# A change to a kernel

A Trainium2 kernel in raw Bass. Each change is traced through the code before it is run; then its result is given, and at the end why.

## The inputs

From the reference program:

~~~python
D_MODEL = 2048
BATCH = 1
SEQ = 256
DEPTH = 1
HEAD_DIM = 64
SWA_HEADS = 16
SWA_KV_HEADS = 2
SWA_WINDOW = 128
DSA_HEADS = 8
DSA_KV_RANK = 128
IDX_HEADS = 8
IDX_DIM = 64
DSA_TOPK_MAX = 256
QBLOCK = 128
RET_HEADS = 8
RET_CHUNK = 128
A_WIDTH = SWA_HEADS * HEAD_DIM
B_WIDTH = DSA_HEADS * HEAD_DIM
C_WIDTH = RET_HEADS * HEAD_DIM
MIX_WIDTH = A_WIDTH + B_WIDTH + C_WIDTH
MIX_COLS = (
    A_WIDTH, SWA_KV_HEADS * HEAD_DIM, SWA_KV_HEADS * HEAD_DIM,
    B_WIDTH, DSA_KV_RANK, IDX_HEADS * IDX_DIM, IDX_DIM, IDX_HEADS,
    C_WIDTH, C_WIDTH, C_WIDTH, C_WIDTH,
)
MIX_IN_WIDTH = sum(MIX_COLS)
MIX_SPLITS = [int(v) for v in np.cumsum(MIX_COLS)[:-1]]
D_FF = 5504
N_MOD = 9
EPS = 1e-6
kernel_name = "hymba_style_swa_dsa_retention_macaron"
_drawn_inputs = setup_inputs
def setup_inputs(seed: int = 0) -> dict:
    key = jax.random.key(seed)
    ks = jax.random.split(key, 17)
    f32 = jnp.float32
    nrm = lambda k, shp, sc: jax.random.normal(k, shp, f32) * sc
    return {
        "x": nrm(ks[0], (BATCH, SEQ, D_MODEL), 1.0),
        "c": nrm(ks[1], (BATCH, D_MODEL), 1.0),
        "ada_w": nrm(ks[2], (DEPTH, D_MODEL, N_MOD * D_MODEL), 0.5 * D_MODEL ** -0.5),
        "ada_b": nrm(ks[3], (DEPTH, N_MOD * D_MODEL), 0.01),
        "norm_g": 1.0 + nrm(ks[4], (DEPTH, 6, D_MODEL), 0.05),
        "ffn1_w_in": nrm(ks[5], (DEPTH, D_MODEL, 2 * D_FF), D_MODEL ** -0.5),
        "ffn1_w_out": nrm(ks[6], (DEPTH, D_FF, D_MODEL), D_FF ** -0.5),
        "ffn2_w_in": nrm(ks[7], (DEPTH, D_MODEL, 2 * D_FF), D_MODEL ** -0.5),
        "ffn2_w_out": nrm(ks[8], (DEPTH, D_FF, D_MODEL), D_FF ** -0.5),
        "mix_w_in": nrm(ks[9], (DEPTH, D_MODEL, MIX_IN_WIDTH), D_MODEL ** -0.5),
        "mix_w_out": nrm(ks[10], (DEPTH, MIX_WIDTH, D_MODEL), MIX_WIDTH ** -0.5),
        "swa_sinks": nrm(ks[11], (DEPTH, SWA_HEADS), 1.0),
        "dsa_kv_norm": 1.0 + nrm(ks[12], (DEPTH, DSA_KV_RANK), 0.05),
        "dsa_w_uk": nrm(ks[13], (DEPTH, DSA_KV_RANK, DSA_HEADS, HEAD_DIM), DSA_KV_RANK ** -0.5),
        "dsa_w_uv": nrm(ks[14], (DEPTH, DSA_KV_RANK, DSA_HEADS, HEAD_DIM), DSA_KV_RANK ** -0.5),
        "ret_norm": 1.0 + nrm(ks[15], (DEPTH, C_WIDTH), 0.05),
    }
def setup_inputs(seed=0):
    import zlib
    import numpy as np
    out = dict(_drawn_inputs(seed))
    spreads = {}
    factors = {}
    for name, (base, spread) in spreads.items():
        noise = np.random.default_rng([zlib.crc32(name.encode()), seed]).standard_normal(out[name].shape)
        drawn = base * np.exp(spread * noise) if base else spread * noise
        out[name] = __import__('jax').numpy.asarray(drawn.astype(out[name].dtype))
    for name, factor in factors.items():
        out[name] = (out[name] * factor).astype(out[name].dtype)
    return out
~~~

## The kernel

This version passes the check below. Parts that the changes do not touch are left out, as marked.

~~~python
from contextlib import ExitStack
import numpy as np
import concourse.bass as bass
from concourse import mybir
ALU = mybir.AluOpType
ACT = mybir.ActivationFunctionType
F32 = mybir.dt.float32
F32R = mybir.dt.float32r
AX_X = mybir.AxisListType.X
P = 128
SEQ, D, DFF = 256, 2048, 5504
TILES = SEQ // P
KD = D // P
NB = 512
HD = 64
A_HEADS, A_KV, B_HEADS, C_HEADS = 16, 2, 8, 8
KV_RANK = 128
EPS = 1e-6
BIG = 1e30
COLS = (A_HEADS * HD, A_KV * HD, A_KV * HD, B_HEADS * HD, KV_RANK, B_HEADS * HD, HD, B_HEADS,
        C_HEADS * HD, C_HEADS * HD, C_HEADS * HD, C_HEADS * HD)
AQ, AK, AV, BQ, BKV, BIQ, BIK, BIW, CQ, CK, CV, CG = [sum(COLS[:i]) for i in range(len(COLS))]
MIX_IN = sum(COLS)
TOPK = min(256, SEQ // 4)
FBLOCKS = -(-DFF // NB)
TAIL = DFF - (FBLOCKS - 1) * NB
LOOP = 8
PBLOCKS = -(-MIX_IN // NB)
PTAIL = MIX_IN - (PBLOCKS - 1) * NB
FFN_GROUPS = 3 * FBLOCKS
G_FFN = (0, FFN_GROUPS + PBLOCKS + 4)
G_IN = FFN_GROUPS
G_OUT = G_IN + PBLOCKS
Y_FFN = (0, 4 * FBLOCKS + 16)
Y_OUT = 4 * FBLOCKS
PRE_USES = 8
STRIPS = 4
OPENING = 3
ADA_PRE = 32
ADA_FFN = (ADA_PRE, ADA_PRE + 64 + 32)
ADA_IN = ADA_PRE + 64
MODS_PRE = ((0, 1), (1, 2))
MODS_FFN = (((2, 1), (3, 2), (4, 3), (5, 0)), ((8, 3),))
MODS_IN = ((6, 1), (7, 2))
def need(eng, sem, value):
    if isinstance(value, int) and value <= 0:
        return
    eng.wait_ge(sem, value)
def build(nc, x_in, c_in, ada_w, ada_b, norm_g, f1_in, f1_out, f2_in, f2_out, m_in, m_out, sinks_in,
          kvn_in, uk_in, uv_in, rn_in, consts, out):
    ctx = ExitStack()
    with ctx:
        def sb(name, shape, dt=F32):
            return ctx.enter_context(nc.sbuf_tensor(name, shape, dt))
        def sem(name):
            return ctx.enter_context(nc.semaphore(name))
# ... lines 57 to 65 left out
        def ada_raw_slot(s):
            return ada_raw[:, s, :]
# ... lines 68 to 78 left out
        assert 3 * D + TILES * MIX_IN <= 4 * D + work_w
        ident = sb("ident", [P, P])
        ones = sb("ones", [P, P])
        dist_a = sb("dist_a", [P, 3 * P])
# ... lines 83 to 131 left out
        ps_g = ctx.enter_context(nc.psum_tensor("ps_g", [P, 2, NB], F32))
        ps_u = ctx.enter_context(nc.psum_tensor("ps_u", [P, 2, NB], F32))
        ps_t = ctx.enter_context(nc.psum_tensor("ps_t", [P, 2, NB], F32))
        ps_y = ctx.enter_context(nc.psum_tensor("ps_y", [P, 2, NB], F32))
        banks = [q[:, i, :] for q in (ps_g, ps_u, ps_t, ps_y) for i in range(2)]
        w_landed = [sem(f"w_landed{s}") for s in range(4)]
        ada_landed = [sem(f"ada_landed{s}") for s in range(4)]
# ... lines 139 to 161 left out
        s_done, s_biased, e_done, p_ready = sem("s_done"), sem("s_biased"), sem("e_done"), sem("p_ready")
        pt_done, pt_copied, pv_done = sem("pt_done"), sem("pt_copied"), sem("pv_done")
        ol_copied, o_hi_done, o_lo_done = sem("ol_copied"), sem("o_hi_done"), sem("o_lo_done")
        r_done, r_decayed, ro_copied = sem("r_done"), sem("r_decayed"), sem("ro_copied")
# ... lines 166 to 173 left out
        def cols_of(a):
            return lambda t: proj[:, t, a:a + P]
        TP = [((cols_of(AQ + 2 * P * b), cols_of(AQ + 2 * P * b + P)), qT_a[:, 2 * b:2 * b + 2, :]) for b in range(4)]
# ... lines 177 to 180 left out
        TP_AB = len(TP)
        TP += [((cols_of(CQ + 2 * P * b), cols_of(CQ + 2 * P * b + P)), cqT[:, 2 * b:2 * b + 2, :]) for b in range(2)]
        TP += [((cols_of(CK + 2 * P * b), cols_of(CK + 2 * P * b + P)), ckT[:, 2 * b:2 * b + 2, :]) for b in range(2)]
        HEADS = A_HEADS + B_HEADS
        STEPS = HEADS + 7
        def pair_step(q):
            return 2 * q + (5 if q < A_HEADS // 2 else 7)
        slope = [2.0 ** (-8.0 * (i + 1) / A_HEADS) for i in range(A_HEADS)]
        slope += [2.0 ** (-8.0 * (i + 1) / B_HEADS) for i in range(B_HEADS)]
        def ada_after_lo(n, total, a):
            return (a + 1) * total // n - 1
        def ada_after_w(n, total, a):
            return min(a * total // n + 1, total - 1)
        block = ctx.enter_context(nc.Block())
        @block.sync
        def _(sp):
            def load_group(g, src_of, hooks=None, first=0):
                for s in range(4):
                    dst, src = src_of(s)
                    sp.wait_ge(lo_done, 8 * g - 8 + 2 * s + 2)
                    sp.dma_start(dst, src).then_inc(w_landed[s], 16)
                    if hooks:
                        hooks(first + s)
            def in_cols(view, col, width):
                return lambda s: (w_raw[:, s, :, 0:width], view[:, 4 * s:4 * s + 4, bass.ds(col, width)])
            def out_rows(view, chunk, chunks):
                return lambda s: (w_raw[:, s, 0:chunks, :], view[:, bass.ds(chunk, chunks), s * NB:(s + 1) * NB])
            def ada_hook(mods, base, i, weights):
                n = 2 * len(mods)
                def hook(at):
                    for a in range(n):
                        if ada_after_w(n, weights, a) != at:
                            continue
                        kk, m = divmod(a, len(mods))
                        count = base + n * i + a
                        sp.wait_ge(ada_done, count - 1)
                        sp.dma_start(ada_raw[:, a % 2, :],
                                     ada_v[bass.ds(2 * i + kk, 1), :, mods[m][0] * D:(mods[m][0] + 1) * D]
                                     .rearrange("k p n -> p (k n)")).then_inc(ada_landed[a % 2], 16)
# ... lines 220 to 225 left out
                def hidden(j, g, width, hooks):
                    load_group(g, in_cols(win, j * NB, width), hooks, 0)
                    load_group(g + 1, in_cols(win, j * NB + DFF, width), hooks, 4)
                    load_group(g + 2, out_rows(wout, (j - 1) * 4, 4), hooks, 8)
# ... lines 230 to 239 left out
            def load_gpost(n, ada_count):
                sp.wait_ge(ada_done, ada_count)
                sp.dma_start(ada_raw[:, 0, :], norm_g[0, 2 * n + 1:2 * n + 2, :].broadcast_to((P, D))).then_inc(gpost_landed, 16)
# ... lines 243 to 246 left out
            def first_modulation(s):
                for a in range(8):
                    kg, m = divmod(a, 2)
                    count = 8 * s + a
                    need(sp, ada_done, count - 3)
                    sp.dma_start(first_slots[a % 4].rearrange("p (k n) -> p k n", n=NB),
                                 ada_w[0].rearrange("(k p) n -> p k n", p=P)[:, 4 * kg:4 * kg + 4, m * D + s * NB:m * D + (s + 1) * NB]
                                 ).then_inc(ada_landed[a % 4], 16)
            first_modulation(0)
            for s in range(STRIPS):
                if s + 1 < STRIPS:
                    first_modulation(s + 1)
                for b, col in enumerate((0, DFF, NB)):
                    q = OPENING * s + b
                    need(sp, lo_done, 2 * (q - 4) + 2)
                    sp.dma_start(w_raw[:, q % 4], win_v[0][:, 4 * s:4 * s + 4, col:col + NB]).then_inc(w_landed[q % 4], 16)
            ffn_loads(0)
            load_gpost(0, ADA_IN)
            def pair(i, g, hooks):
                load_group(g, in_cols(min_v, 2 * NB * i, NB), hooks, 0)
                load_group(g + 1, in_cols(min_v, 2 * NB * i + NB, NB), hooks, 4)
            def in_hook(i):
                def hook(at):
                    for a in range(8):
                        if ada_after_w(8, 8, a) != at:
                            continue
                        kk, m = divmod(a, 2)
                        sp.wait_ge(ada_done, ADA_IN + 8 * i + a - 1)
                        sp.dma_start(ada_raw[:, a % 2, :],
                                     ada_v[bass.ds(4 * i + kk, 1), :, MODS_IN[m][0] * D:(MODS_IN[m][0] + 1) * D]
                                     .rearrange("k p n -> p (k n)")).then_inc(ada_landed[a % 2], 16)
                return hook
            def first_hook(at):
                if at == 1:
                    sp.wait_ge(gates_ready, 1)
                    sp.wait_ge(modcol_done, 6)
                in_hook(0)(at)
# ... lines 284 to 309 left out
            def start_acc(mod, pos):
                nc.gpsimd.memset(acc[:, pos, :], 0.0).then_inc(acc_zero, 1)
                count[0] += 1
                pool.wait_ge(acc_zero, count[0])
                pool.dma_start(acc[0:1, pos, :], ada_b[0:1, mod * D:(mod + 1) * D]).then_inc(bias_landed, 16)
                pool.wait_ge(bias_landed, 16 * count[0])
            powers = [0]
            def power(lo, hi):
                powers[0] += 1
                pool.wait_ge(var_ready, powers[0])
                nc.gpsimd.tensor_tensor(rstd[:, lo:hi], ss[:, lo:hi], neghalf[:, 0:hi - lo], ALU.pow).then_inc(rstd_ready, 1)
# ... lines 321 to 346 left out
        def _(act):
            act.dma_start(ident[:, :], consts[:, 0:128]).then_inc(ident_landed, 16)
            act.dma_start(x_sb[:, :, :], x_in[0].rearrange("(t p) d -> p t d", p=P)).then_inc(x_landed, 16)
            act.dma_start(dist_a[:, :], consts[:, 128:512]).then_inc(const_landed, 16)
# ... lines 351 to 353 left out
            act.wait_ge(small_done, 1)
            nc.scalar.activation(gpre[:, :, :], ps_y[:, 0, 0:3 * KD].rearrange("p (n k) -> p n k", k=KD), ACT.Copy)
            nc.scalar.activation(bias1[:, :, :], ps_y[:, 0, 4 * KD:6 * KD].rearrange("p (n k) -> p n k", k=KD), ACT.Copy)
            nc.scalar.activation(cond[:, :], ps_y[:, 0, 3 * KD:4 * KD], ACT.Silu).then_inc(cond_ready, 1)
            chain = [0]
            def link(ins):
                chain[0] += 1
                ins.then_inc(act_chain, 1)
                act.wait_ge(act_chain, chain[0])
            def hi_group(g, chunks, width, hooks=None, units=range(8)):
                for u in units:
                    s, hf = divmod(u, 2)
                    if hf == 0:
                        act.wait_ge(w_landed[s], 16 + 16 * g)
                    n = min(2, chunks - 2 * hf)
                    need(act, pe_used, 8 * g + u - 3)
                    nc.scalar.activation(w_hi[:, u % 4, 0:n, 0:width],
                                         w_raw[:, s, 2 * hf:2 * hf + n, 0:width], ACT.Copy).then_inc(hi_done, 1)
                    for h in (hooks or {}).get(u, ()):
                        h()
            def silu_of(j, g, width):
                def f():
                    act.wait_ge(pe_used, 8 * g + 8)
                    need(act, h_done, j)
                    nc.scalar.activation(silu[:, :, 0:width], ps_g[:, :, 0:width], ACT.Silu).then_inc(silu_done, 1)
                return f
            def ht_hi(j, chunks):
                def f():
                    act.wait_ge(ht_done, j + 1)
                    nc.scalar.activation(hT_hi[:, 0:chunks, :],
                                         ps_t[:, :, :].rearrange("p b (c n) -> p (b c) n", n=SEQ)[:, 0:chunks, :],
                                         ACT.Copy).then_inc(ht_hi_done, 1)
                return f
# ... lines 387 to 391 left out
                def hidden(j, g, width):
                    hi_group(g, 4, width)
                    hi_group(g + 1, 4, width, {2: [silu_of(j0 + j, g, width)], 3: [ht_hi(j0 + j - 1, 4)]})
                    hi_group(g + 2, 4, NB)
                if f == 0:
                    def silu_1():
                        act.wait_ge(h_done, 1)
                        act.wait_ge(pe_used, 2 * OPENING * STRIPS)
                        nc.scalar.activation(silu[:, :, :], ps_t[:, :, :], ACT.Silu).then_inc(silu_done, 1)
# ... lines 401 to 408 left out
            def y_squares(n, y0):
                for b in range(4):
                    act.wait_ge(y_added, y0 + b + 1)
                    if b >= 2:
                        act.wait_ge(ysq_done, 4 * n + b - 1)
                    for t in range(TILES):
                        ins = nc.scalar.activation(junk[:, (2 * b + t) % 4 * NB:((2 * b + t) % 4 + 1) * NB],
                                                   yacc[:, t, b * NB:(b + 1) * NB], ACT.Square, accum_out=ssy[:, t, b:b + 1])
                    ins.then_inc(ysq_done, 1)
            def x_squares(n):
                for t in range(TILES):
                    if n == 0:
                        act.wait_ge(x_landed, 16)
                    else:
                        act.wait_ge(x_new, TILES * (n - 1) + t + 1)
                        act.wait_ge(ysq_done, 4 * n)
                    nc.scalar.activation(junk, x_sb[:, t, :], ACT.Square, accum_out=ss[:, 2 + t:3 + t]).then_inc(xsq_done, 1)
                    act.wait_ge(xsq_done, 2 * n + t + 1)
            def row_scale(n):
                act.wait_ge(rb_done, n + 1)
                nc.scalar.activation(rbc[:, :], ps_y[:, 1, 0:SEQ], ACT.Copy).then_inc(rb_copied, 1)
            def xt_hi(n, b):
                def f():
                    act.wait_ge(xt_scaled, 8 * n + b + 1)
                    for c in range(2):
                        k = 2 * b + c
                        ins = nc.scalar.activation(xT_hi[:, k, :], junk[:, (k % 8) * SEQ:(k % 8 + 1) * SEQ], ACT.Identity,
                                                   bias=modcol[:, n, 1, k:k + 1])
                    ins.then_inc(xt_hi_done, 1)
                return f
            def xt_hooks(n):
                return {4: [xt_hi(n, 3)], 5: [xt_hi(n, 4)], 6: [xt_hi(n, 5)], 7: [xt_hi(n, 6), xt_hi(n, 7)]}
            def into_part(n, g):
                hi_group(g, 4, NB, None, range(4))
                x_squares(n)
                row_scale(n)
                for b in range(3):
                    xt_hi(n, b)()
# ... lines 447 to 466 left out
            def proj_out(b, pairs, width):
                def f():
                    act.wait_ge(pe_used, 8 * (G_IN + b) + 8)
                    nc.scalar.activation(proj[:, :, bass.ds(b * NB, width)], pairs[:, :, 0:width], ACT.Copy).then_inc(proj_done, 1)
                return f
            hi_group(G_IN, 4, NB, xt_hooks(1), range(4, 8))
            hi_group(G_IN + 1, 4, NB, {2: [proj_out(0, ps_g, NB)]})
            with act.Fori(1, PBLOCKS // 2) as i:
                hi_group(G_IN + 2 * i, 4, NB, {2: [proj_out(2 * i - 1, ps_u, NB)]})
                hi_group(G_IN + 2 * i + 1, 4, NB, {2: [proj_out(2 * i, ps_g, NB)]})
            hi_group(G_IN + PBLOCKS - 1, 4, PTAIL, {2: [proj_out(PBLOCKS - 2, ps_u, NB)]})
            proj_out(PBLOCKS - 1, ps_g, PTAIL)()
            act.wait_ge(proj_done, PBLOCKS)
# ... lines 480 to 484 left out
            def copy_transposes(b0, b1):
                for b in range(b0, b1):
                    act.wait_ge(tp_done, b + 1)
                    nc.scalar.activation(TP[b][1], ps_y[:, b % 2, :].rearrange("p (c n) -> p c n", n=SEQ), ACT.Copy).then_inc(tp_copied, 1)
            copy_transposes(0, TP_AB)
            act.wait_ge(ukT_done, 1)
            nc.scalar.activation(w_ukT, ps_y[:, 0, :].rearrange("p (c n) -> p c n", n=P), ACT.Copy).then_inc(ukT_copied, 1)
            for h in range(B_HEADS):
                act.wait_ge(ql_done, h + 1)
                nc.scalar.activation(qlatT[:, h, :], ps_y[:, h % 2, 0:SEQ], ACT.Copy).then_inc(ql_copied, 1)
            def pair_hi(q):
                if q < A_HEADS // 2:
                    act.wait_ge(pv_done, 2 * q + 2)
                else:
                    act.wait_ge(uv_done, 2 * q + 2 - A_HEADS)
                nc.scalar.activation(xT_hi[:, q, :], ps_t[:, q % 2, 0:SEQ], ACT.Copy).then_inc(o_hi_done, 1)
            for step in range(STEPS):
                h = step
                if h < HEADS:
                    st = stat[:, h % 2, :]
                    act.wait_ge(s_biased, h + 1)
                    need(act, pt_done, h - 1)
                    nc.scalar.activation(pr[:, h % 2, 0:P], sc[:, h % 2, 0:P], ACT.Exp, bias=st[:, 2:3], scale=HD ** -0.5,
                                         accum_out=st[:, 4:5])
# ... lines 509 to 513 left out
                if 0 <= h < HEADS:
                    act.wait_ge(pt_done, h + 1)
                    need(act, pv_done, h - 1)
                    nc.scalar.activation(pT[:, h % 2, :], ps_u[:, h % 2, 0:3 * P], ACT.Copy).then_inc(pt_copied, 1)
                h = step - 4 - A_HEADS
                if 0 <= h < B_HEADS:
                    act.wait_ge(pv_done, A_HEADS + h + 1)
                    need(act, uv_done, h - 1)
                    nc.scalar.activation(olatT[:, h % 2, :], ps_y[:, h % 2, 0:SEQ], ACT.Copy).then_inc(ol_copied, 1)
                for q in range(HEADS // 2):
                    if step == pair_step(q):
# ... lines 525 to 531 left out
            for b in range(2):
                act.wait_ge(oct_done, b + 1)
                nc.scalar.activation(xT_hi[:, 12 + 2 * b:14 + 2 * b, :], ps_y[:, b, :].rearrange("p (c n) -> p c n", n=SEQ),
                                     ACT.Copy).then_inc(o_hi_done, 1)
            for g in range(4):
# ... lines 537 to 542 left out
        def _(dve):
            chain = [0]
            def link(ins):
                chain[0] += 1
                ins.then_inc(dve_chain, 1)
                dve.wait_ge(dve_chain, chain[0])
            def lo_group(g, chunks, width, hooks=None, units=range(8)):
                for u in units:
                    s, hf = divmod(u, 2)
                    n = min(2, chunks - 2 * hf)
                    dve.wait_ge(hi_done, 8 * g + u + 1)
                    nc.vector.tensor_tensor(w_lo[:, u % 4, 0:n, 0:width], w_raw[:, s, 2 * hf:2 * hf + n, 0:width],
                                            w_hi[:, u % 4, 0:n, 0:width].bitcast(F32), ALU.subtract).then_inc(lo_done, 1)
                    for h in (hooks or {}).get(u, ()):
                        h()
            def ada_unit(raw, landed, count, k, pos, done):
                def f():
                    dve.wait_ge(landed[0], landed[1])
                    dve.wait_ge(ada_done, done)
                    nc.vector.scalar_tensor_tensor(acc[:, pos, :], raw, cond[:, bass.ds(k, 1)], acc[:, pos, :],
                                                   ALU.mult, ALU.add).then_inc(ada_done, 1)
                return f
            def ada_hooks(mods, base, i, units, k0, hooks):
                n = 8 if units == 16 else 2 * len(mods)
                for a in range(n):
                    kk, m = divmod(a, len(mods))
                    count = base + n * i + a
                    use = (base - ADA_PRE) // 2 + (n // 2) * i + a // 2
                    unit = ada_unit(ada_raw[:, a % 2, :], (ada_landed[a % 2], 16 * (PRE_USES + use) + 16), count, k0 + kk, mods[m][1], count)
                    hooks.setdefault(ada_after_lo(n, units, a), []).append(unit)
                return hooks
            def y_add(g, idx, n):
                ps = ps_t if n % 2 else ps_y
                def f():
                    dve.wait_ge(pe_used, 8 * g + 2 * n + 2)
                    need(dve, y_added, idx)
                    cols = yacc[:, :, n * NB:(n + 1) * NB]
                    nc.vector.tensor_tensor(cols, ps[:, :, :], cols, ALU.add).then_inc(y_added, 1)
                return f
            def h_mul(j, g, width, used=None):
                def f():
                    dve.wait_ge(silu_done, j + 1)
                    dve.wait_ge(pe_used, 8 * g + 8 if used is None else used)
                    need(dve, ht_done, j)
                    nc.vector.tensor_tensor(hbuf[:, :, 0:width], ps_u[:, :, 0:width], silu[:, :, 0:width],
                                            ALU.mult).then_inc(h_done, 1)
                return f
            def ht_lo(j, chunks):
                def f():
                    dve.wait_ge(ht_hi_done, j + 1)
                    nc.vector.tensor_tensor(hT_lo[:, 0:chunks, :],
                                            ps_t[:, :, :].rearrange("p b (c n) -> p (b c) n", n=SEQ)[:, 0:chunks, :],
                                            hT_hi[:, 0:chunks, :].bitcast(F32), ALU.subtract).then_inc(ht_lo_done, 1)
                return f
            def mod_cols(n, which, pairs):
                def f():
                    for b, ps in enumerate(pairs):
                        dve.wait_ge(cols_done, 4 * n + 2 * which + b + 1)
                        picked = ada_raw[:, 1, b * 1024:(b + 1) * 1024].rearrange("p (k q) -> p k q", q=P)
                        link(nc.vector.tensor_tensor(picked, ps[:, :, :].rearrange("p b (k q) -> p (b k) q", q=P),
                                                     ident[:, :].unsqueeze(1).broadcast_to((P, 8, P)), ALU.mult))
                        ins = nc.vector.reduce_sum(modcol[:, n, 1 - which, 8 * b:8 * b + 8], picked, AX_X)
                        if b == 0 or which == 1:
                            link(ins)
                    if which == 1:
                        ins = nc.vector.scalar_tensor_tensor(modcol[:, n, 0, :], modcol[:, n, 0, :], 1.0, gpre[:, n, :], ALU.add, ALU.mult)
                    ins.then_inc(modcol_done, 1)
                return f
            def gates(n, pos, weight):
                def f():
                    dve.wait_ge(gpost_landed, 16 * n + 16)
                    dve.wait_ge(gbc_done, n + 1)
                    for b, ps in enumerate((ps_g, ps_u)):
                        part = slice(2 * b * NB, 2 * (b + 1) * NB)
                        last = nc.vector.scalar_tensor_tensor(
                            acc[:, pos, part], ps[:, :, :].rearrange("p b n -> p (b n)"), weight, ada_raw[:, 0, part],
                            ALU.mult, ALU.mult)
                    last.then_inc(gates_ready, 1)
                return f
            def ffn_dve(f):
# ... lines 623 to 654 left out
                if f == 0:
                    tail[6] = [mod_cols(1, 0, (ps_g, ps_u))]
                    tail[7].append(mod_cols(1, 1, (ps_g, ps_u)))
                lo_group(gy, TAIL // P, NB, tail)
            norms = [0]
            def norm_scale(col, width):
                nc.vector.tensor_scalar(ss[:, col:col + 2], ss[:, col:col + 2], 1.0 / width, EPS, ALU.mult, ALU.add).then_inc(var_ready, 1)
                norms[0] += 1
                dve.wait_ge(rstd_ready, norms[0])
            def residual(n, pos, g, y0):
                def gated(b):
                    dve.wait_ge(ysq_done, 4 * n + b + 1)
                    cols = slice(b * NB, (b + 1) * NB)
                    nc.vector.tensor_tensor(yacc[:, :, cols], yacc[:, :, cols],
                                            acc[:, pos, cols].unsqueeze(1).broadcast_to((P, TILES, NB)), ALU.mult).then_inc(y_gated, 1)
# ... lines 670 to 684 left out
            def input_scale(n):
                dve.wait_ge(xsq_done, 2 * n + 2)
                norm_scale(2, D)
                for t in range(TILES):
                    last = nc.vector.tensor_scalar(diag[:, t, :], ident[:, :], rstd[:, 2 + t:3 + t], None, ALU.mult)
                last.then_inc(diag_ready, 1)
            def xt_scale(n, b):
                def f():
                    if b == 0:
                        dve.wait_ge(rb_copied, n + 1)
                    dve.wait_ge(modcol_done, b // 2 + 1 if n == 0 else 2 * n + 4)
                    dve.wait_ge(xt_done, 8 * n + b + 1)
                    need(dve, xt_lo_done, 8 * n + b - 3 if b >= 4 else 0)
                    for c in range(2):
                        k = 2 * b + c
                        xT = xT_raw[:, k, :] if n == 0 else banks[b][:, c * SEQ:(c + 1) * SEQ]
                        last = nc.vector.scalar_tensor_tensor(junk[:, (k % 8) * SEQ:(k % 8 + 1) * SEQ], xT,
                                                              modcol[:, n, 0, k:k + 1], rbc[:, :], ALU.mult, ALU.mult)
                    last.then_inc(xt_scaled, 1)
                return f
            def xt_lo(n, b):
                def f():
                    dve.wait_ge(xt_hi_done, 8 * n + b + 1)
                    dve.wait_ge(xt_scaled, 8 * n + b + 1)
                    for c in range(2):
                        k = 2 * b + c
                        last = nc.vector.scalar_tensor_tensor(xT_lo[:, k, :], junk[:, (k % 8) * SEQ:(k % 8 + 1) * SEQ], modcol[:, n, 1, k:k + 1],
                                                              xT_hi[:, k, :].bitcast(F32), ALU.add, ALU.subtract)
                    last.then_inc(xt_lo_done, 1)
                return f
            def xt_hooks(n):
                return {4: [xt_scale(n, 4), xt_lo(n, 3)], 5: [xt_scale(n, 5), xt_lo(n, 4)], 6: [xt_scale(n, 6), xt_lo(n, 5)],
                        7: [xt_scale(n, 7), xt_lo(n, 6), xt_lo(n, 7)]}
            def into_part(n, g):
                lo_group(g, 4, NB, None, range(4))
                input_scale(n)
                for b in range(3):
                    xt_scale(n, b)()
                    if b:
                        xt_lo(n, b - 1)()
                xt_scale(n, 3)()
                xt_lo(n, 2)()
# ... lines 727 to 753 left out
            def first_cols(s):
                dve.wait_ge(cols_done, s + 1)
                cols = slice(4 * s, 4 * s + 4)
                sums = ps_y[:, 0, 0:2 * KD].rearrange("p (n k) -> p n k", k=KD)[:, :, cols]
                link(nc.vector.tensor_tensor(bias1[:, :, cols], sums, bias1[:, :, cols], ALU.add))
                nc.vector.tensor_copy(modcol[:, 0, 1, cols], bias1[:, 0, cols])
                nc.vector.scalar_tensor_tensor(modcol[:, 0, 0, cols], bias1[:, 1, cols], 1.0, gpre[:, 0, cols],
                                               ALU.add, ALU.mult).then_inc(modcol_done, 1)
            def first_lo(v):
                lo_group(v // 8, 4, NB, None, range(v % 8, v % 8 + 1))
            def first_chunks(s):
                first_cols(s)
                xt_scale(0, 2 * s)()
                xt_scale(0, 2 * s + 1)()
                xt_lo(0, 2 * s)()
# ... lines 769 to 788 left out
            def in_pair(i):
                hooks = ada_hooks(MODS_IN, ADA_IN, i, 16, 4 * i, {})
                first = {k: h for k, h in hooks.items() if k < 8}
                if isinstance(i, int):
                    for k, h in xt_hooks(1).items():
                        first.setdefault(k, []).extend(h)
                lo_group(G_IN + 2 * i, 4, NB, first, range(4 if isinstance(i, int) else 0, 8))
                lo_group(G_IN + 2 * i + 1, 4, NB, {k - 8: h for k, h in hooks.items() if k >= 8})
# ... lines 797 to 801 left out
            with dve.Fori(1, PBLOCKS // 2) as i:
                in_pair(i)
            lo_group(G_IN + PBLOCKS - 1, 4, PTAIL, {2: [mod_cols(2, 0, (ps_t, ps_y))], 7: [mod_cols(2, 1, (ps_t, ps_y))]})
            dve.wait_ge(proj_done, PBLOCKS)
            for n_, a in enumerate((AK, AK + HD, BIK)):
# ... lines 807 to 828 left out
            def top_round():
                for t in range(TILES):
                    keys = slice(0, P) if t == 0 else slice(P, 3 * P)
                    last = nc.vector.max(top8[:, t, :], pick[:, keys])
                link(last)
                for t in range(TILES):
                    keys = slice(0, P) if t == 0 else slice(P, 3 * P)
                    last = nc.vector.match_replace(pick[:, keys], top8[:, t, :], pick[:, keys], -3e38)
                link(last)
            def selected_distances():
                link(nc.vector.tensor_scalar(dist_sel, pick, -2e38, BIG, ALU.is_ge, ALU.mult))
                link(nc.vector.tensor_tensor(dist_sel, dist_sel, dist_b[:, :], ALU.max))
            side_work = {s: top_round for s in range(TOPK // 8)}
            side_work[TOPK // 8] = selected_distances
            def pair_lo(q):
                dve.wait_ge(o_hi_done, q + 1)
                nc.vector.tensor_tensor(xT_lo[:, q, :], ps_t[:, q % 2, 0:SEQ], xT_hi[:, q, :].bitcast(F32), ALU.subtract).then_inc(o_lo_done, 1)
            for step in range(STEPS):
                h = step
                if h < HEADS:
                    st = stat[:, h % 2, :]
                    dist = dist_a[:, :] if h < A_HEADS else dist_sel
                    dve.wait_ge(s_done, h + 1)
                    need(dve, e_done, h - 1)
                    link(nc.vector.scalar_tensor_tensor(sc[:, h % 2, :], dist, -slope[h] * HD ** 0.5, ps_g[:, h % 2, 0:3 * P],
                                                        ALU.mult, ALU.add))
# ... lines 855 to 875 left out
            for h in range(C_HEADS):
                dve.wait_ge(r_done, h + 1)
                need(dve, ro_done_head, h - 1)
                nc.vector.tensor_tensor(sc[:, h % 2, 0:SEQ], ps_g[:, h % 2, 0:SEQ], decay[:, h, :], ALU.mult)
                nc.vector.tensor_tensor(sc[:, h % 2, SEQ:3 * P], ps_g[:, h % 2, SEQ:3 * P], decay[:, h, 0:P], ALU.mult).then_inc(r_decayed, 1)
# ... lines 881 to 898 left out
            for b in range(2):
                dve.wait_ge(o_hi_done, HEADS // 2 + b + 1)
                last = nc.vector.tensor_tensor(xT_lo[:, 12 + 2 * b:14 + 2 * b, :], ps_y[:, b, :].rearrange("p (c n) -> p c n", n=SEQ),
                                               xT_hi[:, 12 + 2 * b:14 + 2 * b, :].bitcast(F32), ALU.subtract)
            last.then_inc(mix_ready, 1)
# ... lines 904 to 916 left out
            residual(2, 3, G_FFN[1] + FFN_GROUPS - 1, Y_FFN[1] + 4 * FBLOCKS - 4)
        @block.tensor
        def _(pe):
            def unit(a_hi, a_lo, chunk0, b, n, width, out_of, first, last_unit):
                for t in range(TILES):
                    rows = slice(t * P, (t + 1) * P)
                    for c in range(n):
                        k = chunk0 + c
                        start, stop = first and c == 0, last_unit and c == n - 1
                        o = out_of(t)
                        nc.tensor.matmul(o, a_hi[:, k, rows], w_hi[:, b, c, 0:width], start=start, stop=False)
                        nc.tensor.matmul(o, a_hi[:, k, rows], w_lo[:, b, c, 0:width], start=False, stop=False)
                        ins = nc.tensor.matmul(o, a_lo[:, k, rows], w_hi[:, b, c, 0:width], start=False, stop=stop)
                return ins
            def in_group(g, width, ps, part=None, hooks=None):
                if part is not None:
                    pe.wait_ge(xt_scaled, 8 * part + 2)
                for u in range(8):
                    pe.wait_ge(lo_done, 8 * g + u + 1)
                    if part is not None:
                        pe.wait_ge(xt_lo_done, 8 * part + u + 1)
                    unit(xT_hi, xT_lo, 2 * u, u % 4, 2, width, lambda t: ps[:, t, 0:width], u == 0, u == 7).then_inc(pe_used, 1)
                    for h in (hooks or {}).get(u, ()):
                        h()
            def out_group(g, a_hi, a_lo, chunk0, chunks, y0, blocks=range(4)):
                for n in blocks:
                    ps = ps_t if n % 2 else ps_y
                    need(pe, y_added, y0 + n - 1)
                    for hf in range(2):
                        m = min(2, chunks - 2 * hf)
                        pe.wait_ge(lo_done, 8 * g + 2 * n + hf + 1)
                        ins = unit(a_hi, a_lo, chunk0 + 2 * hf, (2 * n + hf) % 4, m, NB, lambda t: ps[:, t, :], hf == 0, hf == 1)
                        ins.then_inc(pe_used, 1)
            def transpose_h(j, chunks, y_before):
                pe.wait_ge(h_done, j + 1)
                need(pe, y_added, y_before)
                for c in range(chunks):
                    for t in range(TILES):
                        col = (c % 2) * SEQ + t * P
                        ins = nc.tensor.transpose(ps_t[:, c // 2, col:col + P], hbuf[:, t, c * P:(c + 1) * P], ident[:, :])
                ins.then_inc(ht_done, 1)
            def mod_rows(pos, pairs, free, count):
                pe.wait_ge(ada_done, count)
                for b, ps in enumerate(pairs):
                    pe.wait_ge(*free[b])
                    for n in range(2):
                        col = (2 * b + n) * NB
                        ins = nc.tensor.matmul(ps[:, n, :], ones[:, :], acc[:, pos, col:col + NB], start=True, stop=True)
                    ins.then_inc(cols_done, 1)
            def gate_rows(pos, count):
                pe.wait_ge(ada_done, count)
                for n in range(4):
                    ps = (ps_g, ps_u)[n // 2]
                    ins = nc.tensor.matmul(ps[:, n % 2, :], ones[:, :], acc[:, pos, n * NB:(n + 1) * NB], start=True, stop=True)
                ins.then_inc(gbc_done, 1)
            def x_transposes(b, t):
                for c in range(2):
                    k = 2 * b + c
                    ins = nc.tensor.transpose(banks[b][:, c * SEQ + t * P:c * SEQ + (t + 1) * P],
                                              x_sb[:, t, k * P:(k + 1) * P], ident[:, :])
                return ins
            def row_scale(n):
                pe.wait_ge(diag_ready, n + 1)
                for t in range(TILES):
                    ins = nc.tensor.matmul(ps_y[:, 1, t * P:(t + 1) * P], ones[:, :], diag[:, t, :], start=True, stop=True)
                ins.then_inc(rb_done, 1)
                pe.wait_ge(rb_copied, n + 1)
            def transpose_x(n):
                for t in range(TILES):
                    pe.wait_ge(x_new, TILES * (n - 1) + t + 1)
                    for b in range(7):
                        ins = x_transposes(b, t)
                        if t == 1:
                            ins.then_inc(xt_done, 1)
                row_scale(n)
                x_transposes(7, 0)
                x_transposes(7, 1).then_inc(xt_done, 1)
            def ffn_pe(f):
                g0, j0, y0 = G_FFN[f], f * FBLOCKS, Y_FFN[f]
                if f == 1:
                    in_group(g0, NB, ps_g, 2 * f)
                    in_group(g0 + 1, NB, ps_u)
                def hidden(j, g, width):
                    need(pe, silu_done, j0 + j)
                    in_group(g, width, ps_g)
                    transpose_h(j0 + j - 1, 4, y0 + 4 * (j - 1))
                    need(pe, h_done, j0 + j)
                    in_group(g + 1, width, ps_u)
                    pe.wait_ge(ht_lo_done, j0 + j)
                    out_group(g + 2, hT_hi, hT_lo, 0, 4, y0 + 4 * (j - 1))
                if f == 0:
                    pe.wait_ge(h_done, 1)
                    def first_transpose():
                        pe.wait_ge(silu_done, 2)
                        transpose_h(0, 4, 0)
                    in_group(g0 + 3, NB, ps_u, None, {2: [first_transpose]})
                    pe.wait_ge(ht_lo_done, 1)
                    out_group(g0 + 4, hT_hi, hT_lo, 0, 4, y0)
                else:
                    hidden(1, g0 + 2, NB)
                with pe.Fori(0, LOOP) as i:
                    hidden(i + 2, g0 + 5 + 3 * i, NB)
                last = FBLOCKS - 1
                hidden(last, g0 + 5 + 3 * LOOP, TAIL)
                gate_rows(1 if f == 0 else 3, ADA_IN if f == 0 else ADA_FFN[1] + 16)
                transpose_h(j0 + last, TAIL // P, y0 + 4 * last)
                pe.wait_ge(ht_lo_done, j0 + FBLOCKS)
                g, yl = g0 + 8 + 3 * LOOP, y0 + 4 * last
                if f == 0:
                    out_group(g, hT_hi, hT_lo, 0, TAIL // P, yl, range(0, 2))
                    mod_rows(3 - 1, (ps_g, ps_u), ((gates_ready, 1), (gates_ready, 1)), ADA_IN)
                    out_group(g, hT_hi, hT_lo, 0, TAIL // P, yl, range(2, 3))
                    mod_rows(3, (ps_g, ps_u), ((modcol_done, 5), (modcol_done, 5)), ADA_IN)
                    out_group(g, hT_hi, hT_lo, 0, TAIL // P, yl, range(3, 4))
                else:
                    out_group(g, hT_hi, hT_lo, 0, TAIL // P, yl)
            pe.wait_ge(ident_landed, 16)
            pe.wait_ge(c_landed, 16 * 5)
            nc.tensor.transpose(ps_y[:, 0, 0:6 * KD], small_rows[:, :], ident[0:6 * KD, 0:6 * KD]).then_inc(small_done, 1)
            pe.wait_ge(x_landed, 16)
            for b in range(8):
                need(pe, xt_copied, b - 5)
                for c in range(2):
                    for t in range(TILES):
                        k = 2 * b + c
                        ins = nc.tensor.transpose(banks[b % 6][:, c * SEQ + t * P:c * SEQ + (t + 1) * P],
                                                  x_sb[:, t, k * P:(k + 1) * P], ident[:, :])
                ins.then_inc(xt_done, 1)
            pe.wait_ge(consts_set, 1)
            row_scale(0)
            pe.wait_ge(cond_ready, 1)
            pe.wait_ge(xt_copied, 8)
            def first_sums(s):
                pe.wait_ge(ada_done, 8 * s + 8)
                need(pe, modcol_done, s)
                for m in range(2):
                    for k in range(4 * s, 4 * s + 4):
                        ins = nc.tensor.matmul(ps_y[:, 0, m * KD + k:m * KD + k + 1], acc[:, MODS_PRE[m][1], k * P:(k + 1) * P],
                                               ones[:, 0:1], start=True, stop=True)
                ins.then_inc(cols_done, 1)
            first_sums(0)
            for s in range(STRIPS):
                for b, ps in enumerate((ps_g, ps_u, ps_t)):
                    for hf in range(2):
                        if b == 0 and hf == 0 and s + 1 < STRIPS:
                            first_sums(s + 1)
                        v = 2 * (OPENING * s + b) + hf
                        pe.wait_ge(lo_done, v + 1)
                        pe.wait_ge(xt_lo_done, 2 * s + hf + 1)
                        unit(xT_hi, xT_lo, 4 * s + 2 * hf, v % 4, 2, NB, lambda t: ps[:, t, :], s == 0 and hf == 0,
                             s == STRIPS - 1 and hf == 1).then_inc(pe_used, 1)
            ffn_pe(0)
            transpose_x(1)
            in_group(G_IN, NB, ps_g, 1)
            in_group(G_IN + 1, NB, ps_u)
            with pe.Fori(1, PBLOCKS // 2) as i:
                pe.wait_ge(proj_done, 2 * i - 1)
                in_group(G_IN + 2 * i, NB, ps_g)
                pe.wait_ge(proj_done, 2 * i)
                in_group(G_IN + 2 * i + 1, NB, ps_u)
            pe.wait_ge(proj_done, PBLOCKS - 2)
            in_group(G_IN + PBLOCKS - 1, PTAIL, ps_g, None,
                     {0: [lambda: mod_rows(1, (ps_t, ps_y), ((xt_scaled, 16), (xt_scaled, 16)), ADA_FFN[1])],
                      3: [lambda: mod_rows(2, (ps_t, ps_y), ((modcol_done, 7), (modcol_done, 7)), ADA_FFN[1])]})
            pe.wait_ge(modcol_done, 8)
            def transposes(b0, b1):
                for b in range(b0, b1):
                    need(pe, tp_copied, b - 1)
                    if b == 4:
                        pe.wait_ge(kdup_done, 1)
                    if b == TP_AB - 1:
                        pe.wait_ge(kdup_done, 2)
                    for c in range(2):
                        for t in range(TILES):
                            col = c * SEQ + t * P
                            ins = nc.tensor.transpose(ps_y[:, b % 2, col:col + P], TP[b][0][c](t), ident[:, :])
                    ins.then_inc(tp_done, 1)
            pe.wait_ge(proj_done, PBLOCKS)
            transposes(0, TP_AB)
            pe.wait_ge(tab_landed, 16 * 3)
            pe.wait_ge(tp_copied, TP_AB)
            for c in range(4):
                ins = nc.tensor.transpose(ps_y[:, 0, c * P:(c + 1) * P], w_uk[:, c * P:(c + 1) * P], ident[:, :])
            ins.then_inc(ukT_done, 1)
            pe.wait_ge(ukT_copied, 1)
            for h in range(B_HEADS):
                need(pe, ql_copied, h - 1)
                rows = slice((h % 2) * HD, (h % 2 + 1) * HD)
                nc.tensor.matmul(ps_y[:, h % 2, 0:SEQ], w_ukT[rows, h // 2, :], qT_b[rows, h // 2, :],
                                 start=True, stop=True).then_inc(ql_done, 1)
            def two_tiles(bank, q_of, keys):
                nc.tensor.matmul(bank[:, 0:P], q_of(0), keys[:, 0:P], start=True, stop=True)
                return nc.tensor.matmul(bank[:, P:3 * P], q_of(1), keys, start=True, stop=True)
            for h in range(B_HEADS):
                rows = slice((h % 2) * HD, (h % 2 + 1) * HD)
                need(pe, lg_used, h - 1)
                two_tiles(ps_g[:, h % 2, :], lambda t: iqT[rows, h // 2, t * P:(t + 1) * P], ikT[rows, :]).then_inc(lg_done, 1)
            pe.wait_ge(lg_used, B_HEADS)
            pe.wait_ge(ql_copied, B_HEADS)
            pe.wait_ge(modcol_done, 8)
            for step in range(STEPS):
                h = step
                if h < HEADS:
                    need(pe, s_biased, h - 1)
                    if h < A_HEADS:
                        rows = slice((h % 2) * HD, (h % 2 + 1) * HD)
                        ins = two_tiles(ps_g[:, h % 2, :], lambda t: qT_a[rows, h // 2, t * P:(t + 1) * P],
                                        akT[rows, h // (A_HEADS // A_KV), :])
                    else:
                        ins = two_tiles(ps_g[:, h % 2, :], lambda t: qlatT[:, h - A_HEADS, t * P:(t + 1) * P], ckvT)
                    ins.then_inc(s_done, 1)
                h = step - 2
                if 0 <= h < HEADS:
                    pe.wait_ge(p_ready, h + 1)
                    need(pe, pt_copied, h - 1)
                    for c in range(2):
                        nc.tensor.transpose(ps_u[:, h % 2, c * P:(c + 1) * P], pr[:, h % 2, c * P:(c + 1) * P], ident[:, :])
                    nc.tensor.transpose(ps_u[:, h % 2, 2 * P:3 * P], pr[:, h % 2, 2 * P:3 * P], ident[:, :]).then_inc(pt_done, 1)
                h = step - 3
                if 0 <= h < HEADS:
                    pe.wait_ge(pt_copied, h + 1)
                    if h < A_HEADS:
                        q = h // 2
                        need(pe, o_lo_done, q - 1)
                        kv = AV + (h // (A_HEADS // A_KV)) * HD
                        o = ps_t[(h % 2) * HD:(h % 2 + 1) * HD, q % 2, 0:SEQ]
                        values = [proj[:, t, kv:kv + HD] for t in range(TILES)]
                    else:
                        need(pe, ol_copied, h - A_HEADS - 1)
                        o = ps_y[:, h % 2, 0:SEQ]
                        values = [ckv[:, t, :] for t in range(TILES)]
                    nc.tensor.matmul(o, values[0], pT[:, h % 2, 0:SEQ], start=True, stop=False)
                    ins = nc.tensor.matmul(o[:, P:SEQ], values[1], pT[:, h % 2, SEQ:3 * P], start=False, stop=True)
                    ins.then_inc(pv_done, 1)
                h = step - 5
                if A_HEADS <= h < HEADS:
                    q = h // 2
                    pe.wait_ge(ol_copied, h - A_HEADS + 1)
                    pe.wait_ge(o_lo_done, q - 1)
                    ins = nc.tensor.matmul(ps_t[(h % 2) * HD:(h % 2 + 1) * HD, q % 2, 0:SEQ],
                                           w_uv[:, (h - A_HEADS) * HD:(h - A_HEADS + 1) * HD], olatT[:, h % 2, :], start=True, stop=True)
                    ins.then_inc(uv_done, 1)
            pe.wait_ge(ol_copied, B_HEADS)
            transposes(TP_AB, len(TP))
            pe.wait_ge(tp_copied, len(TP))
            pe.wait_ge(o_lo_done, HEADS // 2)
            for step in range(C_HEADS + 1):
                h = step
                if h < C_HEADS:
                    rows = slice((h % 2) * HD, (h % 2 + 1) * HD)
                    need(pe, r_decayed, h - 1)
                    nc.tensor.matmul(ps_g[:, h % 2, 0:SEQ], ckT[rows, h // 2, 0:P], cqT[rows, h // 2, :], start=True, stop=True)
                    nc.tensor.matmul(ps_g[:, h % 2, SEQ:3 * P], ckT[rows, h // 2, P:SEQ], cqT[rows, h // 2, P:SEQ],
                                     start=True, stop=True).then_inc(r_done, 1)
                h = step - 1
                if h >= 0:
                    pe.wait_ge(r_decayed, h + 1)
                    v = [proj[:, t, CV + h * HD:CV + (h + 1) * HD] for t in range(TILES)]
                    cols = slice(h * HD, (h + 1) * HD)
                    nc.tensor.matmul(ps_t[:, 0, cols], sc[:, h % 2, 0:P], v[0], start=True, stop=True)
                    nc.tensor.matmul(ps_t[:, 1, cols], sc[:, h % 2, P:SEQ], v[0], start=True, stop=False)
                    nc.tensor.matmul(ps_t[:, 1, cols], sc[:, h % 2, SEQ:3 * P], v[1], start=False, stop=True).then_inc(ro_done_head, 1)
            pe.wait_ge(oc_ready, 1)
            for b in range(2):
                for c in range(2):
                    for t in range(TILES):
                        k = 2 * b + c
                        ins = nc.tensor.transpose(ps_y[:, b, c * SEQ + t * P:c * SEQ + (t + 1) * P], cent[:, t, k * P:(k + 1) * P], ident[:, :])
                ins.then_inc(oct_done, 1)
            pe.wait_ge(mix_ready, 1)
            for g in range(4):
                if g == 3:
                    gate_rows(0, ADA_IN)
                out_group(G_OUT + g, xT_hi, xT_lo, 4 * g, 4, Y_OUT + 4 * g)
            transpose_x(2)
            ffn_pe(1)
_INS = ["x", "c", "ada_w", "ada_b", "norm_g", "ffn1_w_in", "ffn1_w_out", "ffn2_w_in", "ffn2_w_out", "mix_w_in", "mix_w_out",
        "swa_sinks", "dsa_kv_norm", "dsa_w_uk", "dsa_w_uv", "ret_norm"]
def shape_constants():
    i = np.arange(P)[:, None].astype(np.float64)
    j = np.arange(P)[None, :].astype(np.float64)
    own = np.where(j <= i, i - j, BIG)
    window = np.where(j > i, i - j + P, BIG)
    gamma = 1.0 - 2.0 ** (-5.0 - np.arange(C_HEADS))
    q = np.arange(SEQ)[None, None, :]
    diff = q - np.arange(P)[:, None, None]
    decays = np.where(diff >= 0, gamma[None, :, None] ** np.maximum(diff, 0), 0.0) * HD ** -0.5
    parts = [np.eye(P), own, window, own, own, i - j + P, own, decays.reshape(P, -1)]
    return np.concatenate(parts, axis=1).astype(np.float32)
def kernel(**inputs):
    import concourse.bacc as _bacc
    from concourse.bass_utils import run_bass_kernel_spmd as _run
    nc = _bacc.Bacc("TRN2", target_bir_lowering=False, num_devices=1)
    arrays, args = {}, []
    given = {name: np.ascontiguousarray(inputs[name]) for name in _INS}
    given["consts"] = shape_constants()
    for name, a in given.items():
        arrays[f"in_{name}"] = a
        args.append(nc.dram_tensor(f"in_{name}", a.shape, mybir.dt.from_np(a.dtype), kind="ExternalInput").ap())
    args.append(nc.dram_tensor("out", (1, SEQ, D), F32, kind="ExternalOutput").ap())
    build(nc, *args)
    r = _run(nc, [arrays], core_ids=[0])
    return r.results[0]["out"]
~~~

## The check

Each version is built for the chip and then run in the instruction-level simulator with its race detector on. The run must end, and the outputs must be finite and agree with the reference within bounds. A version can fail by a data race, a semaphore race, a deadlock, NaN or inf, wrong values, a read of memory that it has not written, or a refusal by the build. The simulator fills memory that was never written with NaN and refuses most reads of bytes that still belong to an earlier tile. The race detector takes semaphore waits and drains, with what follows from them, as order. Queue order serves between TensorE's matmuls and transposes, except in the row-tile case below; on another engine it does not order a compute instruction's write after an earlier compute instruction's read, whatever the distance. It also counts as data races, when nothing orders them, two engines on one PSUM bank and 32-partition quadrant, reads included; two matmuls from different row tiles of one tiling mode into one bank and quadrant; and two Pool instructions in which different Q7 cores both read or both write the same 16 partitions, the cores being counted from each operand's start partition. A wait on an engine's compute instruction covers its earlier compute instructions. Most reads of SBUF or PSUM bytes last written under another tensor's name are refused, padding included.

## Change 1, to the kernel above

~~~diff
--- before.py
+++ after.py
@@ -1114,6 +1114,9 @@
             pe.wait_ge(lg_used, B_HEADS)
             pe.wait_ge(ql_copied, B_HEADS)
             pe.wait_ge(modcol_done, 8)
+            def keep_warm(b, n):
+                for _ in range(n):
+                    nc.tensor.matmul(ps_u[:, b, 3 * P:4 * P], ident[:, :], ident[:, :], start=True, stop=True)
             for step in range(STEPS):
                 h = step
                 if h < HEADS:
@@ -1127,8 +1130,9 @@
                     ins.then_inc(s_done, 1)
                 h = step - 2
                 if 0 <= h < HEADS:
+                    need(pe, pt_copied, h - 1)
+                    keep_warm(h % 2, 3)
                     pe.wait_ge(p_ready, h + 1)
-                    need(pe, pt_copied, h - 1)
                     for c in range(2):
                         nc.tensor.transpose(ps_u[:, h % 2, c * P:(c + 1) * P], pr[:, h % 2, c * P:(c + 1) * P], ident[:, :])
                     nc.tensor.transpose(ps_u[:, h % 2, 2 * P:3 * P], pr[:, h % 2, 2 * P:3 * P], ident[:, :]).then_inc(pt_done, 1)
~~~

### Trace

1. Hunk 1 defines `keep_warm(b, n)`, which issues n matmuls of `ident` by `ident` into `ps_u[:, b, 3 * P:4 * P]` with start and stop set and no increment. Hunk 2, at step h+2, moves `need(pe, pt_copied, h - 1)` ahead of `pe.wait_ge(p_ready, h + 1)` and puts `keep_warm(h % 2, 3)` between them. The touched places are ps_u banks 0 and 1, columns 384 to 511, `ident`, and the order of two waits.

2. Are the operands legal? `ident = sb("ident", [P, P])` is F32 in SBUF and serves as both stationary and moving operand, 128 by 128. The output is F32 [128, 128]. Columns 384..511 occupy bytes 1536..2047 of a 2 KiB bank, so it stays inside one bank. F32 by F32 matmuls already run in `row_scale` with `ones` and `diag`. `ident` is written by ACT's DMA and PE executed `pe.wait_ge(ident_landed, 16)` at its start. These operands are legal and initialised.

3. Which engine reads ps_u during the attention loop? ACT does: `nc.scalar.activation(pT[:, h % 2, :], ps_u[:, h % 2, 0:3 * P], ...)`, after `act.wait_ge(pt_done, h + 1)`, with `pt_copied` incremented. The columns differ from the new ones, but the Trainium skill's PSUM page says that two engines on one bank and quadrant collide whatever the address, so the bank must be free.

4. Run the guard by hand.
   - h=0 (step 2), bank 0: the need is -1, skipped.
   - h=1 (step 3), bank 1: the need is 0, skipped.
   - h=2 (step 4), bank 0: pt_copied >= 1, so head 0's copy from bank 0 is finished.
   - h=13, bank 1: pt_copied >= 12, covering head 11, the last reader of bank 1.
   - h=23 (step 25), bank 1: pt_copied >= 22, covering head 21.
   
   In each case the other bank may still be under a copy, for example head h-1, which is a different bank. The moved need stands before the new matmuls, so they never meet the preceding copy.

5. Can the next copy meet the new matmuls? ACT's copy of head h waits for pt_done h+1, incremented by the third transpose, issued after the three matmuls on TensorE. The TensorE page states that matmuls start and complete in program order, and a wait on an instruction covers its earlier ones. The copy therefore follows them.

6. For h=0 and h=1 the matmuls now run without waiting on p_ready. Who last used ps_u? MIX_IN = 4552, so PBLOCKS = 9. ACT's last ps_u reader is `proj_out(PBLOCKS - 2, ps_u, NB)`, counted in proj_done, and PE passed `pe.wait_ge(proj_done, PBLOCKS)` before `transposes(0, TP_AB)`. Earlier DVE readers are `gates`, `mod_cols(1, ...)` and `xt_scale` on banks 2 and 3; the block-1 `in_group` into ps_u already follows them through xt_lo_done and the waits before it. Between projection and the loop PE's printed code writes only ps_y and ps_g, so no new ps_u result exists for a reader. DVE lines 807 to 828 and 855 to 875 and ACT lines 509 to 513 are left out, and nothing is guessed about them. This closes on proj_done.

7. Does swapping waits make a cycle? Both waits preceded the transposes before, and no increment lies between them; the matmuls need nothing. For h=2, pt_copied 1 needs head 0's pt_done, sent at step 2, while PE is at step 4. For h=23, 22 copies need pt_done 22, sent at step 23. PE reaches the transposes under the same pair of conditions, so no cycle arises.

8. Does `start=True` spoil an accumulation? It clears has_written for the whole bank on four quadrants. Open groups in the loop are `o` in ps_t or ps_y, closed within step h+3's pair of matmuls; ps_u holds only transposes and single matmuls. Clearing bits leaves data, and the transposes of head h come later. Data of head h-2 is already copied.

9. Row tiles: the 64-row matmuls by `rows` write ps_g; the `o` matmuls write ps_t or ps_y. The new ones use the full array into ps_u, as do the transposes there. No pair of row tiles meets in that bank.

10. Does the leftover identity reach a reader? ACT reads only columns 0 to 383. Later ps_u users are `x_transposes` for banks 2 and 3, writing all 512 columns, and FFN2's `in_group` with start on u == 0. Both overwrite before reading.

11. Semaphore counts: no increment is added, so pt_done still counts one per head, 24 in all.

12. Weighing: no fault was found. The riskiest access is the new write into the bank ACT copies from, closed by `need(pe, pt_copied, h - 1)` standing ahead of `keep_warm(h % 2, 3)`. The forecast is a pass.

Verdict before the run: it passes the check (chance of passing: 95 in 100).

### Result

The version passed the check.

## Why change 1 passed

A near version failed with a data race:

~~~text
PsumBankConflict: PSUM bank conflict (core 0): Activation READ(ps_y) and the earlier PE WRITE(ps_y) both use PSUM bank 7, partitions 0-31, and nothing orders them: the earlier instruction is PE instruction #4508 and engine Activation is only synchronized with PE instructions through #4499.
Prior Instruction I-7190 :  PE Matmult out=[dt.float32@ps_y_set+768:[[1024, 128], [1, 128]]] in=[dt.float32@ident_set:[[128, 128], [1, 128]], dt.float32@ident_set:[[128, 128], [1, 128]]] start_tensor_calc=True stop_tensor_calc=True tile_size=(128, 128) tile_position=(0, 0) 
[cut]
~~~

From that version to this one:

~~~diff
--- before.py
+++ after.py
@@ -1115,7 +1115,7 @@
             pe.wait_ge(ql_copied, B_HEADS)
             pe.wait_ge(modcol_done, 8)
-            def keep_warm(n):
+            def keep_warm(b, n):
                 for _ in range(n):
-                    nc.tensor.matmul(ps_y[:, 1, SEQ:SEQ + P], ident[:, :], ident[:, :], start=True, stop=True)
+                    nc.tensor.matmul(ps_u[:, b, 3 * P:4 * P], ident[:, :], ident[:, :], start=True, stop=True)
             for step in range(STEPS):
                 h = step
@@ -1131,7 +1131,7 @@
                 h = step - 2
                 if 0 <= h < HEADS:
-                    keep_warm(2)
+                    need(pe, pt_copied, h - 1)
+                    keep_warm(h % 2, 3)
                     pe.wait_ge(p_ready, h + 1)
-                    need(pe, pt_copied, h - 1)
                     for c in range(2):
                         nc.tensor.transpose(ps_u[:, h % 2, c * P:(c + 1) * P], pr[:, h % 2, c * P:(c + 1) * P], ident[:, :])
@@ -1139,5 +1139,4 @@
                 h = step - 3
                 if 0 <= h < HEADS:
-                    keep_warm(2)
                     pe.wait_ge(pt_copied, h + 1)
                     if h < A_HEADS:
~~~

The change could most easily have broken on a bank that another engine reads. The Trainium skill's PSUM page gives the rule: two engines on one bank and quadrant collide, even at disjoint columns. ACT copies `ps_u[:, h % 2, 0:3 * P]` into `pT`, so columns 384 to 511 are not free merely because that copy skips them.

Two lines keep the order. `need(pe, pt_copied, h - 1)` now stands ahead of `keep_warm(h % 2, 3)`, so the copy of head h-2, the bank's previous reader, has finished. The next copy waits on `pt_done` h+1, carried by the third transpose, which follows the warm matmuls on TensorE.

The near version wrote `ps_y[:, 1, SEQ:SEQ + P]`, bank 7, from two unguarded `keep_warm(2)` calls. The message names a PE write at `ps_y_set+768`, which is 512 + 256, and an Activation read synchronized only through #4499, while the write is #4508. The reader is likely the `olatT` copy of an odd latent head, which waits for its `pv_done` and at most an earlier head's `uv_done`, neither of which covers the next step's warm matmuls; the message does not name that instruction. Nothing held PE's next warm matmuls back until `ol_copied`. This version moves them to the bank already guarded on both sides.

On a chip. No chip run of this version is shown, and a pass in the simulator leaves that open.

The trace in hindsight. The forecast was right. Steps 3 to 5 decided it: same bank despite other columns, the moved wait before, `pt_done` after.

Step 10 is false in "Later ps_u users are x_transposes for banks 2 and 3" and FFN2's `in_group`: `gate_rows(0, ADA_IN)` writes ps_u before `transpose_x(2)`, with start set over all 512 columns, so the conclusion stands. Step 6 is false in "Earlier DVE readers are `gates`, `mod_cols(1, ...)` and `xt_scale`": `h_mul` also reads ps_u, before the projection. Step 9 is false outside the loop in "the 64-row matmuls by `rows` write ps_g": the `w_ukT[rows, h // 2, :]` matmuls ahead of the loop write ps_y, which leaves its conclusion about ps_u standing.

Recounted, MIX_IN is 4552, PBLOCKS 9, and the guards for h = 2, 13 and 23 are 1, 12 and 22. Step 6 left DVE and ACT lines unseen; the pass shows no conflict from them in the simulator.

To carry over. When filler matmuls are added to a loop, check the whole PSUM bank they write, in every quadrant they touch: the last read or write of it by another engine must be ordered before them, for example by a wait, and the next one must be ordered after them, for example by a wait on a later TensorE matmul or transpose.
